# A change to a kernel

A Trainium2 kernel in raw Bass. Each change is traced through the code before it is run; then its result is given, and at the end why.

## The inputs

From the reference program:

~~~python
D_MODEL = 2048
BATCH = 1
SEQ = 512
DEPTH = 2
D_MIX = D_MODEL
SSD_WIDTH = D_MIX // 2
SSD_HEAD_DIM = 64
SSD_HEADS = SSD_WIDTH // SSD_HEAD_DIM
SSD_GROUPS = 2
SSD_STATE = 128
SSD_CONV = 4
SSD_CHUNK = 128
SSD_CONV_DIM = SSD_WIDTH + 2 * SSD_GROUPS * SSD_STATE
CFM_WIDTH = D_MIX // 4
CFM_KERNEL = 31
ATT_WIDTH = D_MIX // 4
ATT_HEAD_DIM = 64
ATT_V_DIM = 2 * ATT_HEAD_DIM
ATT_HEADS = ATT_WIDTH // ATT_V_DIM
Q_BLOCK = 128
ROPE_THETA = 10000.0
EPS = 1e-6
SPLIT_SIZES = (
    SSD_WIDTH,
    SSD_CONV_DIM,
    SSD_HEADS,
    CFM_WIDTH,
    CFM_WIDTH,
    CFM_WIDTH,
    ATT_HEADS * 2 * ATT_HEAD_DIM,
    ATT_HEADS * 2 * ATT_HEAD_DIM,
    ATT_HEADS * ATT_V_DIM,
    ATT_WIDTH,
)
D_IN = 6160
DEPTH_2 = 1
PLE_DIM = 256
ATT_HEADS_2 = 16
ATT_HD = 64
ATT_W = ATT_HEADS_2 * ATT_HD
ROT_DIM = ATT_HD // 4
ROPE_THETA_2 = 500000.0
DILATION_CFG = ((128, 1), (512, 4), (2048, 16))
HG_HEADS = 8
HG_DK = 128
HG_DV = 128
HG_W = HG_HEADS * HG_DV
HG_CHUNK = 64
def setup_inputs(seed=0):
    out = dict(first_inputs(seed))
    for name, value in second_inputs(seed + 1).items():
        if name != "x":
            out[name + "_2"] = value
    return out
def setup_inputs(seed=0):
    import zlib
    import numpy as np
    out = dict(_drawn_inputs(seed))
    spreads = {}
    factors = {'norm_w': 3.254,
     'ssd_conv_b': 3.446,
     'ssd_norm_w': 5.198,
     'cfm_conv_b': 8.0,
     'cfm_ln_w': 8.0,
     'cfm_ln_b': 8.0,
     'att_q_norm_w': 8.0,
     'att_k_norm_w': 8.0,
     'att_lambda_q1': 2.686,
     'att_lambda_k1': 4.326,
     'att_lambda_q2': 5.711,
     'att_lambda_k2': 8.0,
     'att_subln_w': 8.0,
     'lb_fwd_2': 64.0,
     'lb_bwd_2': 64.0,
     'ssd_d': 8.0,
     'g_pre_2': 5.572,
     'g_post_2': 8.0,
     'g_hg_2': 8.0,
     'g_ple_2': 7.817}
    for name, (base, spread) in spreads.items():
        noise = np.random.default_rng([zlib.crc32(name.encode()), seed]).standard_normal(out[name].shape)
        drawn = base * np.exp(spread * noise) if base else spread * noise
        out[name] = __import__('jax').numpy.asarray(drawn.astype(out[name].dtype))
    for name, factor in factors.items():
        out[name] = (out[name] * factor).astype(out[name].dtype)
    return out
~~~

## The kernel

This version passes the check below. Parts that the changes do not touch are left out, as marked.

~~~python
import math
from contextlib import ExitStack
import numpy as np
import concourse.bass as bass
from concourse import mybir
F32 = mybir.dt.float32
F32R = mybir.dt.float32r
I32 = mybir.dt.int32
ALU = mybir.AluOpType
ACT = mybir.ActivationFunctionType
AX = mybir.AxisListType
P = 128
T = 512
D = 2048
KT = D // P
NC = T // P
DEPTH = 2
EPS = 1e-6
SSD_W, SSD_H, SSD_HD = 1024, 16, 64
# ... lines 20 to 29 left out
    at, out = 0, {}
# ... lines 31 to 48 left out
class Signal:
    def __init__(self, sem, when, step):
        self.sem, self.step, self.value, self.when = sem, step, 0, when
    def inc(self, *event):
        self.value += self.step
        if event:
            self.when[event] = self.value
        return self.sem, self.step
    def mark(self, *event):
        self.when[event] = self.value
    def at(self, *event):
        return self.sem, self.when.get(event, 1)
    def now(self):
        return self.sem, self.value
# ... lines 63 to 65 left out
class Signals:
    def __init__(self, ctx, nc, when):
        def signal(name, step=1):
            return Signal(ctx.enter_context(nc.semaphore(f"s_{name}")), when.setdefault(name, {}), step)
        self.unit, self.pe, self.act, self.dve = signal("unit"), signal("pe"), signal("act"), signal("dve")
        self.hi, self.lo = signal("hi"), signal("lo")
        self.piece = [[signal(f"piece{b}{n}", 16) for n in range(PIECES)] for b in range(2)]
        self.half = [signal(f"half{n}", 16) for n in "qk"]
        self.raw = [signal(f"raw{b}", 16) for b in range(2)]
        self.con, self.con1, self.par, self.wd, self.pos, self.p = (signal(n, 16) for n in ("con", "con1", "par", "wd", "pos", "p"))
        self.par2 = signal("par2", 16)
        self.acs, self.abc, self.xs = (signal(n, 16) for n in ("acs", "abc", "xs"))
        self.wpp, self.out = ([signal(f"{n}{b}", 16) for b in range(2)] for n in ("wpp", "out"))
# ... lines 79 to 84 left out
def band_after(i):
    return ([(n, 2, i + 1) for n in ("bq", "bk", "bv", "bg")] if i < 7
# ... lines 87 to 89 left out
def _numbered():
    names = []
    for l in range(DEPTH):
# ... lines 93 to 101 left out
        names += [("wo", l, j) for j in range(KT)]
    for i in range(8):
        names += [(n, 2, i) for n in ("bq", "bk", "bv", "bg")]
    names += [(n, 2, 0) for n in ("hf", "hb", "hq", "hv")]
    for j in range(8):
        names += rec_after(j)
    names += [("wo", 2, j) for j in range(KT)] + [("pg", 2, j) for j in range(KT)]
    return {name: u for u, name in enumerate(names)}
UNIT = _numbered()
N_UNITS = len(UNIT)
# ... lines 112 to 118 stand in the diff
        n, l, j = name
        b = u % 2
        if n == "wo":
            b = ((0, 1, 4, 5) if l < DEPTH else (0, 1, 6, 7))[j % 4]
        elif name in UNSCALED and FIRST[l].index(name) >= 2:
            b = {2: 4, 3: 2}[FIRST[l].index(name)]
        bank[u], last[u], held[b] = b, held.get(b), u
    return bank, last
BANK, LAST = _banks()
PAIRS = [(names[n], names[n + 1]) for names in FIRST.values() for n in (0, 2)]
PAIRS += [(("wo", l, KT - 2), ("wo", l, KT - 1)) for l in range(DEPTH)]
PAIRED = frozenset(UNIT[pair[0]] for pair in PAIRS)
# ... lines 131 to 135 left out
CS16 = [slice(k * P, (k + 1) * P) for k in range(KT)]
M31 = CFM_K - 1
CS = [slice(c * P, (c + 1) * P) for c in range(NC)]
# ... lines 139 to 141 left out
def par2(m, name, j=0, n=1):
    return m.par2[:, PAR2[name] + j:PAR2[name] + j + n]
def gain(m, stage):
    return par1(m, "norm_w", 0, KT) if stage < DEPTH else par2(m, "g_pre", 0, KT)
def cols(t, table, name, n):
    return t[:, table[name]:table[name] + n]
def chunks(ap):
    return ap.rearrange("p (c n) -> p c n", n=P)
def flat(ap):
    return ap.rearrange("p a n -> p (a n)")
def halves(ap, row, h, step):
    return bass.AP(ap.tensor, ap.offset + row * T, [ap.ap[0], [2 * h, T // (2 * h)], [step * T + h, 2], [1, h]])
class Memory:
    def __init__(self, ctx, nc):
        self.nc, self.at = nc, (nc.sbuf_base + 31) // 32 * 32
        big = self.tile
        self.xT = big("xT", [P, KT, T])
        self.y = self.xT
        self.h_hi, self.h_lo = big("h_hi", [P, KT, T], F32R), big("h_lo", [P, KT, T], F32R)
# ... lines 161 to 164 left out
        self.ident, self.ones, self.tri = (cols(self.con, CON, n, P) for n in ("ident", "ones", "tri"))
        self.pick = cols(self.con, CON, "pick", SSD_H)
        self.sumsq, self.newton = big("sumsq", [P, T]), big("newton", [P, T])
        self.raw_m = [big(f"raw{n}", [P, MARGIN + T]) for n in range(5)]
        self.raw = [r[:, MARGIN:] for r in self.raw_m]
        self.par1, self.par2 = big("par1", [P, NPAR1]), big("par2", [P, NPAR2])
        self.rs_ssd = big("rs_ssd", [P, T])
        self.lqk, self.lam = big("lqk", [P, 2]), big("lam", [P, 4])
        self.lb, self.one_lb, self.less_lb = (big(n, [P, 2, 8]) for n in ("lb", "one_lb", "less_lb"))
        self.bank = [ctx.enter_context(nc.psum_tensor(f"bank{b}", [P, T], F32)) for b in range(8)]
        self.base = self.at
        self.at = SBUF_END - 4 * NCON1
# ... lines 177 to 180 left out
        self.band, self.rec, self.last = Banded(self), Recurrent(self), Last(self)
# ... lines 182 to 189 left out
        self.at = self.base
# ... lines 191 to 195 left out
        self.sq = [m.bank[6 + b] for b in range(2)]
# ... lines 197 to 200 left out
        self.rs, self.tmp = m.rs_ssd, m.raw[4]
# ... lines 202 to 213 left out
        m.at = m.norm.end
# ... lines 215 to 226 left out
        self.mu, self.rs, self.tmp = t("mu"), t("rs"), t("tmp")
# ... lines 228 to 236 left out
        m.at = m.cfm.uc_end
        self.wT = [t(f"wT{b}", [P, NC, P]) for b in range(2)]
        m.at = m.cfm.end
# ... lines 240 to 245 left out
class Out:
    def __init__(self, m):
        t = m.stage("out")
        self.sq = [m.bank[2 + b] for b in range(2)]
# ... lines 250 to 255 left out
        m.at = m.norm.end
# ... lines 257 to 268 left out
        self.kd, self.cum = [t(f"kd{b}", [P, 2, T]) for b in range(2)], t("cum", [P, 2, NC, P + 1])
        self.th = [t(f"th{b}") for b in range(2)]
        self.lq, self.lk = [t(f"lq{b}") for b in range(2)], [t(f"lk{b}") for b in range(2)]
        weights = t("weights", [P, NC * (T + P)])
        self.am = [weights[:, c * T:(c + 1) * T] for c in range(NC)]
        self.diag = weights[:, :].rearrange("p (c n) -> p c n", n=T + P)
        self.g2, self.small, self.near = t("g2", [P, 2, 2]), t("small", [P, 6, P]), t("near", [P, P])
        self.gz, self.lev = t("gz"), t("lev", [P, NLEV])
class Last:
# ... lines 278 to 290 stand in the diff
    t, bank = nc.tensor, m.bank
    pe, act, dve = s.pe, s.act, s.dve
    def leave(*name):
        pe.mark("fence", *name)
    def begin(u):
        if LAST[u] is not None:
            t.wait_ge(*(dve if LAST[u] in BY_DVE else act).at("evac", LAST[u]))
    def tiles(u, lo, hi):
        b = u % 2
        for k in range(lo, hi):
            if k % (KT // PIECES) == 0:
                t.wait_ge(*s.lo.at(u, k // (KT // PIECES)))
            for w, h in ((m.w_lo[b], m.h_hi), (m.w_hi[b], m.h_lo), (m.w_hi[b], m.h_hi)):
                mm = t.matmul(bank[BANK[u]][:, :], w[:, CS16[k]], h[:, k, :], start=(k == 0 and w is m.w_lo[b]),
                              stop=(k == KT - 1 and w is m.w_hi[b] and h is m.h_hi))
        if hi == KT:
            mm.then_inc(*s.unit.inc(u))
        return mm
    def unit(name, part=0, parts=1):
        u, size = UNIT[name], KT // parts
        if part == 0:
            begin(u)
        tiles(u, part * size, part * size + size)
    def quarters(names, lo, hi):
        for k in range(lo, hi):
            unit(names[k // 4], k % 4, 4)
    def behind(names, stage, lo, hi, free=None):
        us = [UNIT[name] for name in names]
        if lo == 0:
            for u in us:
                begin(u)
        for k in range(lo, hi):
            if stage is not None:
                t.wait_ge(*dve.at("h_lo", stage, k))
            for u in us:
                mm = tiles(u, k, k + 1)
            if k < KT - 1 and (free is not None or k % 4 == 3):
                mm.then_inc(*pe.inc("free", free, k))
            if k < KT - 1 and k % 4 == 3:
                pe.mark("piece", us[0], k // 4)
    def mean_square(*name):
        t.matmul(bank[2][:, :], m.ones, m.sumsq[:, :], start=True, stop=True).then_inc(*pe.inc("ms", *name))
    def turn_x():
        t.wait_ge(*s.con.at("con"))
        for b in range(4):
            t.wait_ge(*s.x[b].at("x"))
            for k in range(4):
                n = 4 * b + k
                if b:
                    t.wait_ge(*act.at("turned", n - 4))
# ... lines 341 to 344 left out
        t.wait_ge(*dve.at("sumsq", "x", KT - 1))
        mean_square("norm", 0)
    def norm(stage):
        behind(FIRST[stage][0:2], ("raw", stage), 0, 4)
        t.wait_ge(*dve.at("sumsq", stage - 1, KT - 1))
        mean_square("norm", stage)
        behind(FIRST[stage][0:2], ("raw", stage), 4, KT)
    def ssd(l):
# ... lines 353 to 360 left out
        t.wait_ge(*dve.at("ms", "norm", l))
# ... lines 362 to 366 left out
        t.matmul(bank[5][:, 0:2], m.ones[0:64, :], m.lqk[0:64, :], start=True, stop=True).then_inc(*pe.inc("lam", l))
# ... lines 368 to 586 left out
    def banded():
# ... lines 588 to 598 left out
        def scores(n):
# ... lines 600 to 603 left out
            for hh in range(2):
                r = slice(64 * hh, 64 * hh + 64)
                t.matmul(bank[4 + hh][:, :], q.qk[0][r, CS[qb]], q.qk[1][r, :], start=True, stop=True).then_inc(
# ... lines 607 to 647 left out
    def recurrent():
        q = m.rec
        leave("rec")
        def values_in(j):
            t.wait_ge(*act.at("evac", UNIT["hv", 2, j]))
# ... lines 653 to 692 left out
        def finish(j):
            t.wait_ge(*act.at("osq", 3, j))
            t.matmul(bank[7][:, :], m.ones, q.th[0][:, :], start=True, stop=True).then_inc(*pe.inc("ms", "rec", j))
        for j in range(8):
# ... lines 697 to 726 left out
            elif j < 7:
# ... lines 728 to 733 left out
            elif j < 7:
# ... lines 735 to 740 left out
            elif j < 7:
# ... lines 742 to 748 left out
            elif j < 7:
# ... lines 750 to 756 left out
        behind((("wo", 2, 0), ("wo", 2, 1)), ("out", 2), 0, KT)
    def last():
        q = m.last
        leave("last")
        for j in range(2, 8):
            unit(("wo", 2, j))
        t.wait_ge(*s.p.at("p"))
        for k in range(2):
            for c in range(NC):
                mm = t.transpose(bank[2 + k][:, CS[c]], q.pin[:, c, CS[k]], m.ident)
# ... lines 767 to 800 stand in the diff
            norm(l)
        ssd(l)
        conformer(l)
        attention(l)
        out_product(l)
    norm(2)
    banded()
    recurrent()
    last()
def scalar_engine(nc, io, m, s):
    a, bank = nc.scalar, m.bank
    pe, act, dve = s.pe, s.act, s.dve
    def fence(*name):
        act.mark("fence", *name)
        a.wait_ge(*pe.at("fence", *name))
        a.wait_ge(*dve.at("fence", *name))
    def evac(name, dst):
        u = UNIT[name]
        a.wait_ge(*s.unit.at(u))
        a.wait_ge(*act.now())
        a.activation(dst, bank[BANK[u]][:, :], ACT.Copy).then_inc(*act.inc("evac", u))
    def rstd(dst, tmp, *name):
        a.wait_ge(*dve.at("ms", *name))
        a.wait_ge(*act.now())
        a.activation(dst, tmp, ACT.Abs_reciprocal_sqrt).then_inc(*act.inc("rs", *name))
    def silu_parts(src, half, th, *name):
        a.wait_ge(*act.now())
        a.activation(half, src, ACT.Copy, scale=0.5).then_inc(*act.inc())
        a.wait_ge(*act.now())
        a.activation(th, src, ACT.Tanh, scale=0.5).then_inc(*act.inc("silu", *name))
    def keep_x(stage, j):
        if j % 4 == 3:
            at = slice(j - 3, j + 1)
            a.dma_start(io["xs"][at, :, :].rearrange("a p n -> p a n"), m.xT[:, at, :]).then_inc(*s.xs.inc("x", stage))
    def fetch_x(stage):
        for n in range(4):
            at = slice(4 * n, 4 * n + 4)
            a.wait_ge(*dve.at("h_lo", ("out", stage), 4 * n + 3))
            a.dma_start(m.xT[:, at, :], io["xs"][at, :, :].rearrange("a p n -> p a n")).then_inc(*s.xr[n].inc(stage))
    def round_y(stage, lo, hi):
        a.wait_ge(*act.now())
        a.activation(flat(m.h_hi[:, lo:hi, :]), flat(m.y[:, lo:hi, :]), ACT.Copy).then_inc(*act.inc("h_hi", stage, lo))
    def raw_hi(stage, j, src):
        a.wait_ge(*act.now())
        a.activation(m.h_hi[:, j, :], src, ACT.Copy, scale=gain(m, stage)[:, j:j + 1]).then_inc(*act.inc("h_hi", ("raw", stage), j))
    def turn_x():
        a.dma_start(m.con[:, :], io["con"]).then_inc(*s.con.inc("con"))
        a.dma_start(m.par1[:, :], io["par1"][0, :, :]).then_inc(*s.par.inc(0))
        a.wait_ge(*s.par.at(0))
        for n in range(KT):
            a.wait_ge(*pe.at("xt", n))
            a.wait_ge(*act.now())
            a.activation(m.xT[:, n, :], bank[2 + n % 4][:, :], ACT.Copy).then_inc(*act.inc("x", n))
            raw_hi(0, n, bank[2 + n % 4][:, :])
            if n >= 2:
                a.wait_ge(*dve.at("sumsq", "x", n - 2))
            a.wait_ge(*act.now())
            a.activation(m.first.sq[n % 2][:, :], bank[2 + n % 4][:, :], ACT.Square).then_inc(*act.inc("turned", n))
            if n == 4:
                a.dma_start(m.ssd.wd[:, :, :], io["wdt"][0, :, :, :]).then_inc(*s.wd.inc(0))
        for n in range(KT):
            keep_x(0, n)
        a.dma_start(m.con1[:, :], io["con1"]).then_inc(*s.con1.inc("con1"))
        a.dma_start(m.par2[:, :], io["par2"]).then_inc(*s.par2.inc(2))
    def norm(stage, lo, hi):
        q = m.norm
        for j in range(lo, hi):
            a.wait_ge(*dve.at("y", stage, j))
            a.wait_ge(*(pe.at("free", stage, j) if j < KT - 1 else s.unit.at(UNIT[FIRST[stage][3]])))
            a.wait_ge(*act.now())
            a.activation(m.h_hi[:, j, :], q.y[:, j, :], ACT.Copy).then_inc(*act.inc("h_hi", stage, j))
    def ssd(l):
# ... lines 873 to 879 left out
        a.activation(q.parts[:, :], bank[3][:, :], ACT.Copy).then_inc(*act.inc("dt_parts", l))
# ... lines 881 to 886 left out
        a.activation(z, z, ACT.Exp, scale=-1.0).then_inc(*act.inc("dt_z", l))
# ... lines 888 to 906 left out
        a.dma_start(io["acs"], cs).then_inc(*s.acs.inc(l))
# ... lines 908 to 912 left out
        a.activation(q.tok[:, :, :, :].rearrange("p a c h -> p (a c h)"), bank[3][:, 0:3 * NC * SSD_H],
                     ACT.Copy).then_inc(*act.inc("tok", l))
        for g in range(2):
            a.wait_ge(*pe.at("bt", l, g))
            a.wait_ge(*act.now())
            a.activation(q.btok[:, g, :, :], chunks(bank[2][:, :]), ACT.Copy).then_inc(*act.inc("btok", l, g))
        evac(("z", l, 4), m.raw[3])
        fence("decays", l)
        def load_decays(n):
            j = n // 2 + n % 2 * 4
            a.dma_start(q.abc[:, :, :], io["acs"][2 * j:2 * j + 2, :].partition_broadcast(P)).then_inc(*s.abc.inc(l, n))
# ... lines 924 to 928 left out
        def open_z(i, g):
            a.wait_ge(*dve.at("xs", l, i, g))
            a.wait_ge(*act.at("evac", UNIT["z", l, i + 4 * g]))
            silu_parts(m.raw[2 * g + 1], q.half[:, :], q.th[:, :], "z", l, i, g)
        def decay(i, g):
# ... lines 934 to 945 left out
            a.activation(q.dec[:, :, :], q.dec[:, :, :], ACT.Exp, scale=-1.0).then_inc(*act.inc("dec", l, i, g))
# ... lines 947 to 953 left out
        def square_y(i, g):
# ... lines 955 to 958 left out
            a.activation(q.ysq[:, :], m.y[:, i + 4 * g, :], ACT.Square).then_inc(*act.inc("ysq", l, i, g))
# ... lines 960 to 988 left out
    def conformer(l):
        q = m.cfm
        fence("cfm", l)
        def gate(c):
# ... lines 993 to 1051 left out
        for at in (0, 64):
            for dst, src in ((at, at + 32), (at + 32, at)):
                a.dma_start(q.tq[n][dst:dst + 32, :], q.uq[n][src:src + 32, :]).then_inc(*s.half[n].inc("att", l, h))
    def attention(l):
# ... lines 1056 to 1061 left out
        def gate(h):
# ... lines 1063 to 1235 left out
    def recurrent():
        q = m.rec
        fence("rec")
        a.dma_start(q.lev[:, :], io["con3"]).then_inc(*s.con.inc("con3"))
        def gates(j):
            if j:
                a.wait_ge(*dve.at("fk", j - 1))
            for d, of in enumerate(("hf", "hb")):
                a.wait_ge(*act.at("evac", UNIT[of, 2, j]))
                a.wait_ge(*act.now())
                a.activation(q.gx[:, d, :], m.raw[d], ACT.Sigmoid).then_inc(*act.inc("sigmoid", j))
        def open_gate(j):
# ... lines 1248 to 1251 left out
            a.activation(m.sumsq[:, :], m.raw[4], ACT.Tanh, scale=0.5).then_inc(*act.inc("silu", "hg", j))
        def open_query(j):
            if j:
                a.wait_ge(*dve.at("silu", "hq", j - 1))
            a.wait_ge(*act.at("evac", UNIT["hq", 2, j]))
            a.wait_ge(*act.now())
            a.activation(m.rs_ssd[:, :], m.raw[2], ACT.Tanh, scale=0.5).then_inc(*act.inc("silu", "hq", j))
# ... lines 1259 to 1264 left out
        def values_in(j):
            a.wait_ge(*pe.at("vt", 3, j))
            a.wait_ge(*act.now())
            a.activation(q.vtok[:, :, :], chunks(bank[2][:, :]), ACT.Copy).then_inc(*act.inc("vtok", 3, j))
        def far(j):
# ... lines 1270 to 1275 left out
            a.activation(chunks(q.ex[1][:, 0, :]), f[:, :, inc], ACT.Exp).then_inc(*act.inc("far0", j))
# ... lines 1277 to 1282 left out
            a.activation(chunks(q.ex[1][:, 1, :]), g[:, :, exc], ACT.Exp).then_inc(*act.inc("far3", j))
            a.wait_ge(*act.now())
            a.activation(q.g2[:, :, :], q.cum[:, :, 1:3, P], ACT.Exp).then_inc(*act.inc("far4", j))
        def near(j):
            a.wait_ge(*dve.at("near", j))
            for x in range(0, P, 32):
                a.wait_ge(*act.now())
                a.activation(q.diag[x:x + 32, :, x:x + 32], q.near[x:x + 32, :].rearrange("p (c n) -> p c n", n=32),
                             ACT.Copy).then_inc(*act.inc("near", j))
        def far_small(j):
# ... lines 1293 to 1295 left out
            for n, (src, f1) in enumerate(((Q(0, 2), w[0]), (Q(0, 3), w[1]), (q.small[:, 1, :], w[0]), (Q(1, 0), w[2]),
                                           (Q(1, 1), w[3]), (q.small[:, 3, :], w[3]))):
                a.wait_ge(*act.now())
                a.activation(q.small[:, n, :], src, ACT.Copy, scale=f1).then_inc(*act.inc("q2", j))
        def decays(j, n):
            h, ex = HALVES[n], q.ex[n % 2]
            a.wait_ge(*dve.at("diff", j, n))
            for half, scale in ((0, -1.0), (1, 1.0)):
                at = ex[:, :, :].rearrange("p r (m x) -> p r m x", x=2 * h)[:, :, :, half * h:half * h + h]
                a.wait_ge(*act.now())
                a.activation(at, at, ACT.Exp, scale=scale).then_inc(*act.inc("decay", j, n))
        def gather(j):
            a.wait_ge(*pe.at("level", j, 7))
            for c in range(NC):
                a.wait_ge(*act.now())
                a.activation(q.am[c], bank[3 + c][:, :], ACT.Copy).then_inc(*act.inc("am", j))
        def output(j):
            a.wait_ge(*pe.at("o", 3, j))
            a.wait_ge(*act.now())
            a.activation(m.y[:, 8 + j, :], bank[2][:, :], ACT.Copy).then_inc(*act.inc("oT", 3, j))
# ... lines 1316 to 1318 left out
            a.activation(q.th[0][:, :], m.y[:, 8 + j, :], ACT.Square).then_inc(*act.inc("osq", 3, j))
        def rstd_ln(j):
            a.wait_ge(*dve.at("ms", "rec", j))
            a.wait_ge(*act.now())
            a.activation(q.th[0][:, :], q.th[1][:, :], ACT.Ln).then_inc(*act.inc())
        def rstd_exp(j):
            a.wait_ge(*act.now())
            a.activation(q.th[0][:, :], q.th[0][:, :], ACT.Exp, scale=-0.5).then_inc(*act.inc("rs", "rec", j))
# ... lines 1327 to 1383 left out
        rstd_exp(7)
        round_y(stage, 4, 8)
        a.wait_ge(*dve.at("gated", 3, 6))
        round_y(stage, 8, 12)
        round_y(stage, 12, KT - 1)
        a.wait_ge(*dve.at("gated", 3, 7))
        round_y(stage, KT - 1, KT)
        fetch_x(2)
    def last():
# ... lines 1393 to 1451 stand in the diff
        conformer(l)
        attention(l)
        out_product(l)
    banded()
    recurrent()
    last()
def vector_engine(nc, m, s):
    v, bank = nc.vector, m.bank
    pe, act, dve = s.pe, s.act, s.dve
    def fence(*name):
        dve.mark("fence", *name)
        v.wait_ge(*pe.at("fence", *name))
        v.wait_ge(*act.at("fence", *name))
    def rstd_sum(tmp, src, scale, *name):
        v.wait_ge(*dve.now())
        v.tensor_scalar(tmp, src, scale, EPS, ALU.mult, ALU.add).then_inc(*dve.inc("ms", *name))
    def rstd(dst, tmp, *name):
        v.wait_ge(*act.at("rs", *name))
        v.wait_ge(*dve.now())
        v.tensor_tensor(m.newton[:, :], dst, dst, ALU.mult).then_inc(*dve.inc())
        v.wait_ge(*dve.now())
        v.scalar_tensor_tensor(m.newton[:, :], m.newton[:, :], -0.5, tmp, ALU.mult, ALU.mult).then_inc(*dve.inc())
        v.wait_ge(*dve.now())
        v.scalar_tensor_tensor(dst, m.newton[:, :], 1.5, dst, ALU.add, ALU.mult).then_inc(*dve.inc("rstd", *name))
        v.wait_ge(*dve.now())
    def add_square(sq, *name):
        v.wait_ge(*dve.now())
        v.tensor_tensor(m.sumsq[:, :], m.sumsq[:, :], sq, ALU.add).then_inc(*dve.inc(*name))
    def zero_sumsq():
        v.wait_ge(*dve.now())
        v.memset(m.sumsq[:, :], 0.0).then_inc(*dve.inc())
    def silu(dst, half, th, *name):
        v.wait_ge(*act.at("silu", *name))
        v.wait_ge(*dve.now())
        v.scalar_tensor_tensor(dst, th, 1.0, half, ALU.add, ALU.mult).then_inc(*dve.inc("silu", *name))
    def low(stage, j, src):
        v.wait_ge(*act.at("h_hi", stage, j))
        v.wait_ge(*dve.now())
        v.tensor_tensor(m.h_lo[:, j, :], src, m.h_hi[:, j, :].bitcast(F32), ALU.subtract).then_inc(
            *dve.inc("h_lo", stage, j))
    def low_flat(stage, lo, hi):
        v.wait_ge(*act.at("h_hi", stage, lo))
        v.wait_ge(*dve.now())
        v.tensor_tensor(flat(m.h_lo[:, lo:hi, :]), flat(m.y[:, lo:hi, :]), flat(m.h_hi[:, lo:hi, :]).bitcast(F32), ALU.subtract).then_inc(
# ... lines 1496 to 1498 left out
    def turn_x():
# ... lines 1500 to 1504 left out
        for n in range(KT):
            raw_low(0, n)
            v.wait_ge(*act.at("turned", n))
            add_square(m.first.sq[n % 2][:, :], "sumsq", "x", n)
    def raw_low(stage, j):
        v.wait_ge(*act.at("h_hi", ("raw", stage), j))
# ... lines 1511 to 1513 left out
    def root(stage):
        q = m.norm
        v.wait_ge(*pe.at("ms", "norm", stage))
# ... lines 1517 to 1524 left out
    def scaled_units(stage, lo, hi):
        for n in range(lo, hi):
# ... lines 1527 to 1529 left out
            v.tensor_tensor(m.raw[n], bank[BANK[u]][:, :], m.norm.rs[:, :], ALU.mult).then_inc(*dve.inc("evac", u))
# ... lines 1531 to 1533 left out
    def ssd(l):
# ... lines 1535 to 1546 left out
        def conv(x, w, b, *name):
            v.wait_ge(*dve.now())
            v.tensor_scalar(q.acc[:, :], x[:, 0:T], w(0), b, ALU.mult, ALU.add).then_inc(*dve.inc())
            for k in range(1, SSD_K):
                v.wait_ge(*dve.now())
                v.scalar_tensor_tensor(q.acc[:, :], x[:, k:k + T], w(k), q.acc[:, :], ALU.mult, ALU.add).then_inc(
# ... lines 1553 to 1561 left out
        v.tensor_tensor(u, bank[3][0:SSD_H, :], m.norm.rs[0:SSD_H, :], ALU.mult).then_inc(*dve.inc())
        v.wait_ge(*dve.now())
        v.tensor_scalar(u, u, m.par1[0:SSD_H, PAR1["dt_bias"]:PAR1["dt_bias"] + 1], None, ALU.add).then_inc(*dve.inc("dt_u", l))
# ... lines 1565 to 1571 left out
        v.tensor_scalar(w1, z, 1.0, None, ALU.add).then_inc(*dve.inc("dt_w", l))
# ... lines 1573 to 1586 left out
        v.tensor_tensor(w1, w1, dt, ALU.add).then_inc(*dve.inc())
        v.wait_ge(*dve.now())
        v.tensor_tensor(ln, ln, dt, ALU.add).then_inc(*dve.inc())
# ... lines 1590 to 1599 left out
        v.scalar_tensor_tensor(dt, u, 0.0, ln, ALU.max, ALU.add).then_inc(*dve.inc())
# ... lines 1601 to 1694 left out
        for n, at in enumerate(order):
# ... lines 1696 to 1792 left out
    def attention(l):
# ... lines 1794 to 1825 left out
        def gate(h):
# ... lines 1827 to 1832 left out
            v.scalar_tensor_tensor(y, y, 0.5, q.uq[b][:, :], ALU.mult, ALU.mult).then_inc(*dve.inc("gated", l, h))
        def scaled(lo):
            for j in range(lo, lo + 4):
                v.wait_ge(*dve.now())
                v.scalar_tensor_tensor(m.y[:, j, :], m.y[:, j, :], par1(m, "ssd_norm_w", j), m.rs_ssd[:, :], ALU.mult,
                                       ALU.mult).then_inc(*dve.inc("yn", l, j))
# ... lines 1839 to 1882 left out
            v.tensor_tensor(m.xT[:, j, :], bank[BANK[u]][:, :], m.xT[:, j, :], ALU.add).then_inc(*dve.inc("evac", u))
# ... lines 1884 to 1986 left out
    def recurrent():
# ... lines 1988 to 1991 left out
        def gates(j):
            v.wait_ge(*act.at("sigmoid", j))
            for d in range(2):
                v.wait_ge(*dve.now())
                v.tensor_scalar(q.kd[j % 2][:, d, :], q.gx[:, d, :], m.less_lb[:, d, j:j + 1], m.one_lb[:, d, j:j + 1],
                                ALU.mult, ALU.add).then_inc(*dve.inc("kd", j))
        def twice_silu(dst, src, th, *name):
            v.wait_ge(*act.at("silu", *name))
            v.wait_ge(*dve.now())
            v.scalar_tensor_tensor(dst, th, 1.0, src, ALU.add, ALU.mult).then_inc(*dve.inc("silu", *name))
# ... lines 2002 to 2005 left out
        def sums(j):
# ... lines 2007 to 2009 left out
            for d in range(2):
                for c in range(NC):
                    v.wait_ge(*dve.now())
                    v.tensor_tensor_scan(q.cum[:, d, c, 1:P + 1], m.ones, q.gx[:, d, CS[c]], 0.0, ALU.mult,
                                         ALU.add).then_inc(*dve.inc())
        def rest(j):
# ... lines 2016 to 2019 left out
            v.tensor_tensor(chunks(gx[:, 1, :]), ftot, f[:, :, inc], ALU.subtract).then_inc(*dve.inc("frest", j))
            v.wait_ge(*dve.now())
            v.tensor_tensor(chunks(gx[:, 0, :]), gtot, g[:, :, exc], ALU.subtract).then_inc(*dve.inc("grest", j))
# ... lines 2023 to 2038 left out
        def level(j, n):
# ... lines 2040 to 2051 left out
            else:
                v.wait_ge(*dve.now())
                v.tensor_tensor(q.lk[b][:, :], kd[:, 0, :], kd[:, 1, :], ALU.add).then_inc(*dve.inc("lev", j, n))
        def blocks(j):
# ... lines 2056 to 2064 left out
            v.tensor_reduce(q.near[:, :], q.small[:, :, :].rearrange("p l x -> p x l"), AX.X, ALU.add).then_inc(*dve.inc("near", j))
        def mean(j):
            v.wait_ge(*pe.at("ms", "rec", j))
            rstd_sum(q.th[1][:, :], bank[7][:, :], 0.25 / P, "rec", j)
        def finish(j):
# ... lines 2070 to 2072 left out
            v.scalar_tensor_tensor(y, y, par2(m, "g_hg"), q.th[0][:, :], ALU.mult, ALU.mult).then_inc(*dve.inc("o", 3, j))
        def gate(j):
# ... lines 2075 to 2077 left out
            v.scalar_tensor_tensor(y, y, 0.25, q.gz[:, :], ALU.mult, ALU.mult).then_inc(*dve.inc("gated", 3, j))
# ... lines 2079 to 2084 left out
        for j in range(7):
# ... lines 2086 to 2098 left out
            sums(j + 1)
# ... lines 2100 to 2113 left out
        gate(5)
# ... lines 2115 to 2118 left out
        gate(6)
# ... lines 2120 to 2122 left out
        low_flat(stage, 2, 4)
        mean(7)
        low_flat(stage, 4, 8)
        finish(7)
        gate(7)
        low_flat(stage, 8, 12)
        low_flat(stage, 12, KT - 1)
        low(stage, KT - 1, m.y[:, KT - 1, :])
    def last():
        q = m.last
# ... lines 2133 to 2182 stand in the diff
        conformer(l)
        attention(l)
        out_product(l)
    banded()
    recurrent()
    last()
def pool_engine(nc, m, s):
    g = nc.gpsimd
    def split(u, n):
        b, part = u % 2, slice(n * PIECE, (n + 1) * PIECE)
        g.tensor_scalar(m.w_hi[b][:, part], m.w_raw[b][:, part], 1.0, 1.0, ALU.mult, ALU.mult).then_inc(*s.hi.inc(u, n))
        g.wait_ge(*s.hi.at(u, n))
        g.tensor_tensor(m.w_lo[b][:, part], m.w_raw[b][:, part], m.w_hi[b][:, part].bitcast(F32), ALU.subtract).then_inc(
            *s.lo.inc(u, n))
# ... lines 2197 to 2201 left out
    while u < N_UNITS:
# ... lines 2203 to 2205 left out
        for n in range(PIECES):
            if u - 2 in PAIRED and n < PIECES - 1:
                g.wait_ge(*s.pe.at("piece", u - 2, n))
            elif n == 0 or u - 2 in PAIRED:
                g.wait_ge(*s.unit.at(us[-1] - 2))
            for b in us:
                split(b, n)
        u += len(us)
def sync_engine(nc, io, m, s):
    for n in range(PIECES):
        part = io["x"][:, n * 4 * P:(n + 1) * 4 * P].rearrange("(c p) d -> p c d", p=P)
        nc.sync.dma_start(m.first.xin[n][:, :, :], part).then_inc(*s.x[n].inc("x"))
        for u in range(2):
            at = slice(n * PIECE, (n + 1) * PIECE)
            nc.sync.dma_start(m.w_raw[u][:, at], io["wall"][u, :, at]).then_inc(*s.piece[u][n].inc("w"))
    for u in range(2, N_UNITS):
# ... lines 2222 to 2227 stand in the diff
        sync_engine(nc, io, m, s)
        pool_engine(nc, m, s)
        tensor_engine(nc, m, s)
        scalar_engine(nc, io, m, s)
        vector_engine(nc, m, s)
def _constants():
    f = np.float32
    eye = np.eye(P, dtype=f)
    i = np.arange(P)
    blk = ((i[:, None] // 64) == (i[None, :] // 64)).astype(f) / f(64)
# ... lines 2238 to 2244 left out
    con = np.concatenate([eye, np.ones((P, P), f), tri, pick], 1)
# ... lines 2246 to 2267 left out
def _layout(a):
# ... lines 2269 to 2322 left out
    par2 = np.concatenate([cols(a[n][0]) for n in ("g_pre_2", "g_post_2", "g_ple_2", "g_hg_2")] +
# ... lines 2324 to 2327 left out
def kernel(**inputs):
# ... lines 2329 to 2333 left out
    def program(when):
        nc = bacc.Bacc("TRN2", target_bir_lowering=False, num_devices=1, dynamic_dma_scratch_size=1024)
        io = {n: nc.dram_tensor(f"in_{n}", v.shape, mybir.dt.from_np(v.dtype), kind="ExternalInput").ap()
              for n, v in arrays.items()}
        io["out"] = nc.dram_tensor("out", (T, D), F32, kind="ExternalOutput").ap()
        io["xs"] = nc.dram_tensor("x_scratch", (KT, P, T), F32).ap()
        io["acs"] = nc.dram_tensor("acs_scratch", (SSD_H, T), F32).ap()
# ... lines 2341 to 2347 left out
~~~

## The check

Each version is built for the chip and then run in the instruction-level simulator with its race detector on. The run must end, and the outputs must be finite and agree with the reference within bounds. A version can fail by a data race, a semaphore race, a deadlock, NaN or inf, wrong values, a read of memory that it has not written, or a refusal by the build. The simulator fills memory that was never written with NaN and refuses most reads of bytes that still belong to an earlier tile.

## Change 1, to the kernel above

~~~diff
--- before.py
+++ after.py
@@ -112,7 +112,7 @@
 FIRST = {l: [("bc", l, v) for v in range(4)] for l in range(DEPTH)}
 FIRST[2] = [(n, 2, 0) for n in ("bq", "bk", "bv", "bg")]
 UNSCALED = [name for names in FIRST.values() for name in names]
-BY_DVE = frozenset(u for name, u in UNIT.items() if name[0] == "wo" or name in UNSCALED)
+BY_DVE = frozenset(u for name, u in UNIT.items() if (name[0] == "wo" and name[1] < DEPTH) or name in UNSCALED)
 def _banks():
     bank, last, held = {}, {}, {}
     for name, u in UNIT.items():
@@ -278,13 +278,24 @@
     def __init__(self, m):
         t = m.stage("last")
         self.z = t("z", [P, KT, T])
-        self.sq, self.yo = [m.bank[4 + b] for b in range(2)], [t(f"yo{b}") for b in range(4)]
+        self.yo = t("yo", [P, 4, T])
+        self.early = t("early", [P, 8, T])
+        self.pin = self.early[:, 0:4, 0:2 * P]
         self.rs, self.tmp = t("rs"), m.raw[4]
+        self.sums, self.root, self.step = (t(n, [P, 2 * NC]) for n in ("sums", "root", "step"))
+        self.sq = [m.bank[4 + b] for b in range(2)]
         self.pT = m.raw[0:2]
-        self.w = [m.raw[2 + b][:, 0:2 * P].rearrange("p (k n) -> p k n", k=2) for b in range(2)]
-        self.rows = [t(f"rows{b}", [P, NC, 4 * P]) for b in range(2)]
-        self.pin = self.rows[1][:, :, 0:2 * P]
-        self.final = self.yo
+        self.w = [self.yo[:, 2 * b:2 * b + 2, :] for b in range(2)]
+        self.gate = [self.yo[:, b, :] for b in range(2)]
+        self.gained = [self.yo[:, 2 + b, :] for b in range(2)]
+        self.e = [self.early[:, j, :] for j in range(8)] + [self.z[:, 3, :], m.raw[2], m.raw[3], self.z[:, 7, :]]
+        self.e += [m.rs_ssd[:, :], m.newton[:, :], m.raw[4], self.rs[:, :]]
+    def turned(self, j):
+        return self.z[:, j // 4:KT:4, j % 4 * P:j % 4 * P + P]
+EARLY_BANK = (3, 6, 7)
+FREED_BY = {8: 3, 11: 7, 13: 0, 14: 0, 15: KT - 1}
+def product_bank(j):
+    return EARLY_BANK[j % 3] if j < 8 else 2 + j % 2
 def ssd_after(l, i):
     return [(n, l, j) for j in (i + 1, i + 5) for n in ("x", "z")] if i < 3 else [("a", l, 0), ("g", l, 0)]
 def tensor_engine(nc, m, s):
@@ -767,34 +778,56 @@
             mm.then_inc(*pe.inc("pt", k))
         for j in range(8, KT):
             unit(("wo", 2, j))
-        leave("post")
-        t.wait_ge(*dve.at("sumsq", 2, KT - 1))
-        t.wait_ge(*act.at("pT", 0))
-        mean_square("post")
-        pair = (("pg", 2, 0), ("pg", 2, 1))
-        behind(pair, "post", 0, KT)
-        for j in range(KT):
-            b = j % 2
-            if j >= 2:
-                unit(("pg", 2, j))
-                t.wait_ge(*dve.at("gated", j - 2))
-            t.wait_ge(*s.wpp[b].at(j))
+        def product(j):
+            bk = product_bank(j)
+            if j % 4 == 0:
+                t.wait_ge(*s.wpp[j // 4 % 2].at(j // 4))
             if j == 0:
                 t.wait_ge(*act.at("pT", 1))
+            elif j < 3:
+                t.wait_ge(*act.at("evac", UNIT["wo", 2, 13 + j]))
+            elif j == 8:
+                t.wait_ge(*dve.at("ms", "post"))
+            else:
+                t.wait_ge(*act.at("e", j - 2 if j > 9 else j - 3))
             for k in range(2):
-                mm = t.matmul(bank[2 + b][:, :], q.w[b][:, k, :], q.pT[k], start=(k == 0), stop=(k == 1))
+                mm = t.matmul(bank[bk][:, :], q.w[j // 4 % 2][:, k, CS[j % 4]], q.pT[k], start=(k == 0), stop=(k == 1))
             mm.then_inc(*pe.inc("wpp", j))
-        leave("ple")
+        def turn_back(k):
+            t.wait_ge(*(act.at("turned", "x", k - 2) if k >= 2 else act.at("e", 7 - 2 * k)))
+            for c in range(NC):
+                mm = t.transpose(bank[6 + k % 2][:, CS[c]], m.xT[:, k, CS[c]], m.ident)
+            mm.then_inc(*pe.inc("turned", "x", k))
+        def turn_gated(j):
+            t.wait_ge(*act.at("gained", j))
+            if j < 2:
+                t.wait_ge(*act.at("turned", "x", KT - 2 + j))
+            else:
+                t.wait_ge(*act.at("turned", "z", j - 2))
+            for c in range(NC):
+                mm = t.transpose(bank[6 + j % 2][:, CS[c]], q.gained[j % 2][:, CS[c]], m.ident)
+            mm.then_inc(*pe.inc("turned", "z", j))
+        product(0)
+        product(1)
+        t.wait_ge(*dve.at("sumsq", 2, KT - 1))
+        mean_square("post")
+        for j in range(2, 8):
+            product(j)
+        for k in range(KT):
+            behind((("pg", 2, 0), ("pg", 2, 1)), "post", k, k + 1)
+            turn_back(k)
+            if k % 2:
+                product(8 + k // 2)
+        for j in range(2, KT):
+            unit(("pg", 2, j), 0, 2)
+            turn_gated(j - 2)
+            unit(("pg", 2, j), 1, 2)
+        turn_gated(KT - 2)
         t.wait_ge(*dve.at("sumsq", 3, KT - 1))
-        mean_square("ple")
-        for j in range(KT):
-            b = j % 4
-            t.wait_ge(*dve.at("final", j))
-            if j >= 4:
-                t.wait_ge(*act.at("rows", j - 4))
-            for c in range(NC):
-                mm = t.transpose(bank[b][:, CS[c]], q.final[b][:, CS[c]], m.ident)
-            mm.then_inc(*pe.inc("final", j))
+        for c in range(NC):
+            mm = t.matmul(bank[2][:, 2 * c:2 * c + 2], m.sumsq[:, CS[c]], m.ones[:, 0:2], start=True, stop=True)
+        mm.then_inc(*pe.inc("ms", "ple"))
+        turn_gated(KT - 1)
     turn_x()
     for l in range(DEPTH):
         if l:
@@ -1393,59 +1426,93 @@
         q = m.last
         fence("last")
         a.dma_start(q.pin, io["p"].rearrange("(c p) d -> p c d", p=P)).then_inc(*s.p.inc("p"))
-        def load_wpp(j):
-            a.dma_start(q.w[j % 2], io["wpp"][:, :, j * P:(j + 1) * P]).then_inc(*s.wpp[j % 2].inc(j))
+        def load_wpp(n):
+            a.dma_start(q.w[n % 2], io["wpp"][:, :, n * T:(n + 1) * T]).then_inc(*s.wpp[n % 2].inc(n))
+        def root_table():
+            a.activation(q.step[:, :], m.ones[:, 0:2 * NC], ACT.Abs_reciprocal_sqrt).then_inc(*act.inc())
+        def keep_product(j):
+            a.wait_ge(*pe.at("wpp", j))
+            if j in FREED_BY:
+                a.wait_ge(*dve.at("x", FREED_BY[j]))
+            a.wait_ge(*act.now())
+            a.activation(q.e[j], bank[product_bank(j)][:, :], ACT.Copy).then_inc(*act.inc("e", j))
+        def post_hi(j):
+            a.wait_ge(*dve.at("x", j))
+            a.wait_ge(*act.now())
+            a.activation(m.h_hi[:, j, :], m.xT[:, j, :], ACT.Copy).then_inc(*act.inc("h_hi", "post", j))
+        def turned_x(j):
+            a.wait_ge(*pe.at("turned", "x", j))
+            a.wait_ge(*act.now())
+            a.activation(m.xT[:, j, :], bank[6 + j % 2][:, :], ACT.Copy).then_inc(*act.inc("turned", "x", j))
+        def turned_z(j):
+            a.wait_ge(*pe.at("turned", "z", j))
+            a.wait_ge(*act.now())
+            a.activation(q.turned(j), chunks(bank[6 + j % 2][:, :]), ACT.Copy).then_inc(*act.inc("turned", "z", j))
         load_wpp(0)
         load_wpp(1)
         for j in range(KT):
+            u = UNIT["wo", 2, j]
             if j == 8:
                 for k in range(2):
                     a.wait_ge(*pe.at("pt", k))
                     a.wait_ge(*act.now())
                     a.activation(q.pT[k], bank[2 + k][:, :], ACT.Copy).then_inc(*act.inc("pT", k))
-            a.wait_ge(*dve.at("evac", UNIT["wo", 2, j]))
+            if j == KT - 1:
+                root_table()
+            a.wait_ge(*s.unit.at(u))
             if j >= 2:
                 a.wait_ge(*dve.at("sumsq", 2, j - 2))
             a.wait_ge(*act.now())
-            a.activation(q.sq[j % 2][:, :], q.z[:, j, :], ACT.Square).then_inc(*act.inc("zsq", j))
-        fence("post")
+            a.activation(q.sq[j % 2][:, :], bank[BANK[u]][:, :], ACT.Square).then_inc(*act.inc("zsq", j))
+            a.wait_ge(*act.now())
+            a.activation(q.z[:, j, :], bank[BANK[u]][:, :], ACT.Copy, scale=par2(m, "g_post", j)).then_inc(*act.inc("evac", u))
+        keep_product(0)
+        keep_product(1)
         rstd(q.rs[:, :], q.tmp, "post")
-        for j in range(KT):
-            a.wait_ge(*dve.at("x", j))
-            a.wait_ge(*act.now())
-            a.activation(m.h_hi[:, j, :], m.xT[:, j, :], ACT.Copy).then_inc(*act.inc("h_hi", "post", j))
+        keep_product(2)
+        keep_product(3)
+        load_wpp(2)
+        post_hi(0)
+        keep_product(4)
+        post_hi(1)
+        keep_product(5)
+        keep_product(6)
+        post_hi(2)
+        keep_product(7)
+        load_wpp(3)
+        for j in range(3, KT):
+            post_hi(j)
+            turned_x(j - 3)
+            if j % 2 == 0:
+                keep_product(6 + j // 2)
+        turned_x(KT - 3)
+        turned_x(KT - 2)
+        keep_product(KT - 2)
+        turned_x(KT - 1)
+        keep_product(KT - 1)
         for j in range(KT):
             b, u = j % 2, UNIT["pg", 2, j]
+            if j >= 3:
+                turned_z(j - 3)
             if j >= 2:
                 a.wait_ge(*dve.at("gated", j - 2))
             a.wait_ge(*s.unit.at(u))
             a.wait_ge(*act.now())
-            a.activation(q.yo[b][:, :], bank[u % 2][:, :], ACT.Sigmoid).then_inc(*act.inc("evac", u))
+            a.activation(q.gate[b], bank[u % 2][:, :], ACT.Sigmoid).then_inc(*act.inc("evac", u))
             a.wait_ge(*dve.at("gated", j))
             if j >= 2:
                 a.wait_ge(*dve.at("sumsq", 3, j - 2))
             a.wait_ge(*act.now())
-            a.activation(q.sq[b][:, :], q.z[:, j, :], ACT.Square).then_inc(*act.inc("psq", j))
-            if j + 2 < KT:
-                a.wait_ge(*pe.at("wpp", j))
-                load_wpp(j + 2)
-        fence("ple")
-        rstd(q.rs[:, :], q.tmp, "ple")
-        for j in range(KT):
-            b = j % 4
-            a.wait_ge(*pe.at("final", j))
-            a.wait_ge(*act.now())
-            if j >= 8 and b == 0:
-                a.wait_ge(*s.out[j // 4 % 2].at(j // 4 - 2))
-            a.activation(q.rows[j // 4 % 2][:, :, CS[b]], bank[b][:, :].rearrange("p (c d) -> p c d", c=NC), ACT.Copy).then_inc(
-                *act.inc("rows", j))
-            if b == 3:
-                lo, hi = (j - 3) * P, (j + 1) * P
-                a.wait_ge(*act.now())
-                a.dma_start(io["out"][:, lo:hi].rearrange("(c p) d -> p c d", p=P), q.rows[j // 4 % 2][:, :, :]).then_inc(
-                    *s.out[j // 4 % 2].inc(j // 4))
-        for b in range(2):
-            a.wait_ge(*s.out[b].now())
+            a.activation(q.sq[b][:, :], q.e[j], ACT.Square).then_inc(*act.inc("psq", j))
+            if j >= 2:
+                a.wait_ge(*pe.at("turned", "z", j - 2))
+            a.wait_ge(*act.now())
+            a.activation(q.gained[b], q.e[j], ACT.Copy, scale=par2(m, "g_ple", j)).then_inc(*act.inc("gained", j))
+        turned_z(KT - 3)
+        root_table()
+        rstd(q.root[:, :], q.sums[:, :], "ple")
+        turned_z(KT - 2)
+        turned_z(KT - 1)
     turn_x()
     for l in range(DEPTH):
         ssd(l)
@@ -2133,50 +2200,48 @@
         fence("last")
         zero_sumsq()
         for j in range(KT):
-            u, b = UNIT["wo", 2, j], j % 2
-            v.wait_ge(*s.unit.at(u))
-            v.wait_ge(*dve.now())
-            v.tensor_copy(q.z[:, j, :], bank[BANK[u]][:, :]).then_inc(*dve.inc("evac", u))
             v.wait_ge(*act.at("zsq", j))
-            add_square(q.sq[b][:, :], "sumsq", 2, j)
-        fence("post")
+            add_square(q.sq[j % 2][:, :], "sumsq", 2, j)
         v.wait_ge(*pe.at("ms", "post"))
         rstd_sum(q.tmp, bank[2][:, :], 1.0 / D, "post")
         rstd(q.rs[:, :], q.tmp, "post")
-        def scaled(j, gain):
-            v.wait_ge(*dve.now())
-            v.scalar_tensor_tensor(q.z[:, j, :], q.z[:, j, :], par2(m, gain, j), q.rs[:, :], ALU.mult, ALU.mult).then_inc(
-                *dve.inc())
-            v.wait_ge(*dve.now())
         for j in range(KT + 1):
             if j < KT:
-                scaled(j, "g_post")
+                v.wait_ge(*act.at("evac", UNIT["wo", 2, j]))
+                v.wait_ge(*dve.now())
+                v.tensor_tensor(q.z[:, j, :], q.z[:, j, :], q.rs[:, :], ALU.mult).then_inc(*dve.inc())
                 if j % 4 == 0:
                     v.wait_ge(*s.xr[j // 4].at(2))
                 v.wait_ge(*dve.now())
                 v.tensor_tensor(m.xT[:, j, :], m.xT[:, j, :], q.z[:, j, :], ALU.add).then_inc(*dve.inc("x", j))
             if j:
                 low("post", j - 1, m.xT[:, j - 1, :])
+        v.wait_ge(*pe.at("ms", "post"))
         zero_sumsq()
         for j in range(KT):
-            b, u = j % 2, UNIT["pg", 2, j]
-            v.wait_ge(*act.at("evac", u))
-            v.wait_ge(*pe.at("wpp", j))
-            v.wait_ge(*dve.now())
-            v.tensor_tensor(q.z[:, j, :], bank[2 + b][:, :], q.yo[b][:, :], ALU.mult).then_inc(*dve.inc("gated", j))
+            v.wait_ge(*act.at("evac", UNIT["pg", 2, j]))
+            v.wait_ge(*act.at("e", j))
+            v.wait_ge(*dve.now())
+            v.tensor_tensor(q.e[j], q.gate[j % 2], q.e[j], ALU.mult).then_inc(*dve.inc("gated", j))
             v.wait_ge(*act.at("psq", j))
-            add_square(q.sq[b][:, :], "sumsq", 3, j)
-        fence("ple")
+            add_square(q.sq[j % 2][:, :], "sumsq", 3, j)
         v.wait_ge(*pe.at("ms", "ple"))
-        rstd_sum(q.tmp, bank[2][:, :], 1.0 / D, "ple")
-        rstd(q.rs[:, :], q.tmp, "ple")
-        for j in range(KT):
-            b = j % 4
-            scaled(j, "g_ple")
-            if j >= 4:
-                v.wait_ge(*pe.at("final", j - 4))
-            v.wait_ge(*dve.now())
-            v.tensor_tensor(q.final[b][:, :], m.xT[:, j, :], q.z[:, j, :], ALU.add).then_inc(*dve.inc("final", j))
+        rstd_sum(q.sums[:, :], bank[2][:, 0:2 * NC], 1.0 / D, "ple")
+        v.wait_ge(*act.at("rs", "ple"))
+        v.wait_ge(*dve.now())
+        v.tensor_tensor(q.step[:, :], q.root[:, :], q.root[:, :], ALU.mult).then_inc(*dve.inc())
+        v.wait_ge(*dve.now())
+        v.scalar_tensor_tensor(q.step[:, :], q.step[:, :], -0.5, q.sums[:, :], ALU.mult, ALU.mult).then_inc(*dve.inc())
+        v.wait_ge(*dve.now())
+        v.scalar_tensor_tensor(q.root[:, :], q.step[:, :], 1.5, q.root[:, :], ALU.add, ALU.mult).then_inc(*dve.inc())
+        for n in range(KT):
+            c, f = n % NC, n // NC
+            if c == 0:
+                v.wait_ge(*act.at("turned", "z", 4 * f + 3))
+            row = q.z[:, 4 * c + f, :]
+            v.wait_ge(*dve.now())
+            v.scalar_tensor_tensor(chunks(row), chunks(row), q.root[:, 2 * c:2 * c + 1], m.xT[:, 4 * f:4 * f + 4, CS[c]], ALU.mult,
+                                   ALU.add).then_inc(*dve.inc("final", n))
     turn_x()
     for l in range(DEPTH):
         ssd(l)
@@ -2222,6 +2287,13 @@
         b = u % 2
         nc.sync.wait_ge(*s.lo.at(u - 2, PIECES - 1))
         nc.sync.dma_start(m.w_raw[b][:, :], io["wall"][u, :, :]).then_inc(*s.raw[b].inc(u))
+    for f in range(NC):
+        nc.sync.wait_ge(*s.dve.at("final", 4 * f + 3))
+        at = slice(f * T, (f + 1) * T)
+        nc.sync.dma_start(io["out"][:, at].rearrange("(c p) d -> p c d", p=P), m.last.z[:, f:KT:4, :]).then_inc(
+            *s.out[f % 2].inc(f))
+    for b in range(2):
+        nc.sync.wait_ge(*s.out[b].now())
 def build(nc, io, when):
     with ExitStack() as ctx:
         m, s = Memory(ctx, nc), Signals(ctx, nc, when)
~~~

### Trace

1. The hunks in order.
- Hunk 1: `BY_DVE` loses `("wo", 2, j)`, so `begin` waits on `act` for those units.
- Hunk 2, `Last`: `yo` becomes one [P,4,T] tile that also serves as `w`, `gate` and `gained`. `early` [P,8,T] is added, with `pin` inside it. `e` is 16 homes spread over `early`, `z[3]`, `z[7]`, `raw[2..4]`, `rs_ssd`, `newton` and `rs`. There are small tiles `sums`, `root` and `step`, and tables for banks 3, 6, 7 and then 2/3.
- Hunk 3, TensorE: `product`, `turn_back` and `turn_gated`, interleaved with the pg units; the token-major mean goes into bank 2.
- Hunk 4, ScalarE: evacuates wo itself, keeps products, turns x and z back.
- Hunk 5, VectorE: post-norm without gain, gating in `e`, an [P,8] root, final rows in `z`.
- Hunk 6, sync: four output DMAs on `s.out`.

2. Space. Old: z 32768, four yo 8192, rs 2048, rows 16384. New: z 32768, yo 8192, early 16384, rs 2048, three tiles of 32 bytes. Growth is 96 bytes per partition. The limit line is left out; growth this small is not pursued.

3. wo evacuation. ScalarE waits `s.unit.at(u)`, squares the bank into bank 4/5, then copies it with `scale=par2(m, "g_post", j)` into `z[j]` and increments `evac`. TensorE reuses banks 0, 1, 6, 7 four units later. For wo 4, `begin` waits act evac of wo 0, which follows the square through `act.now()`, so both reads are done. pg 0 waits for the last holder of its bank, again on act. Bank 4/5 rewrite at j waits `sumsq 2, j-2`. The square is of the unscaled product and the gain is applied separately, so the mean is the right one. `raw_hi` already uses a [P,1] scale with Copy on this engine, and stage 2 takes it from `par2`.

4. Product banks.
- j=0: bank 3 after `pT 1`.
- j=1: bank 6 after evac wo 14 (14%4=2 gives bank 6).
- j=2: bank 7 after wo 15.
- j=3..7: banks 3, 6, 7, 3, 6 after e 0..4, each the previous holder of that bank.
- j=8: bank 2 after `dve ms post`, the read of the mean.
- j=9: bank 3 after e 6, and product 6 was in bank 3.
- j=10..15: after e j-2.

`turn_back(0)` takes bank 6 after e 7 and `turn_back(1)` bank 7 after e 5. Those are the last products in those banks. The condition `7 - 2 * k` is right.

5. Weights. `w[0]` is yo 0..1, `w[1]` is yo 2..3. `load_wpp(2)` comes after `keep_product(3)`, which waited `pe wpp 3`, so products 0..3 have finished reading. `load_wpp(3)` follows `keep_product(7)` likewise. Product 8 waits `wpp[0]` at 32, product 12 `wpp[1]` at 32; each second DMA is issued only after its first has been waited for, so no count is shared. `gate` and `gained` overwrite yo only after `keep_product(15)`, behind product 15.

6. Is any home in `e` taken early? `early[0..3]` held `pin`; ScalarE waited both `pt` before copying pT, so the transposes are complete. e 8 = z 3 waits `x 3`, e 11 = z 7 waits `x 7`: both after the add that reads the row. e 13 = newton and e 14 = raw[4] wait `x 0`, which is after `rstd` on VectorE. e 15 = rs waits `x 15`, after the last multiply by rs. raw[2], raw[3] and rs_ssd are last used before `fence("last")`. pT sits in raw[0..1], disjoint.

7. Deadlock in the post loop. ScalarE order: keep 2, 3, hi 0, keep 4, hi 1, keep 5, 6, hi 2, keep 7, then hi 3, turned_x 0, hi 4, turned_x 1, keep 8. TensorE: products 2..7, then k=0, turn 0, k=1, turn 1, product 8, k=2. Products 5, 6, 7 need e 2, 3, 4, all earlier on ScalarE. `x 3` on VectorE follows `low(1)`, needing hi 1 only.

Middle, k=8: turn 8 needs turned_x 6, which ScalarE issues at j=9 after hi 9. VectorE's x 9 needs low 7, needing hi 7. Product 12 at k=9 needs e 10, kept at j=8.

End: k=15 needs turned_x 13 and product 15 needs e 13 (j=14). ScalarE ends with turned_x 13, 14, keep 14, turned_x 15, keep 15, matching TensorE. No cycle.

8. xT rewritten in place. `turned_x(k)` overwrites xT[k] after `pe turned x k`. That transpose follows `behind(k)`, which waited `h_lo post k`, VectorE's last read of the untransposed column; ScalarE's own read is earlier under `act.now()`. Closed.

9. pg loop. TensorE at j runs half a unit, `turn_gated(j-2)`, the other half. The transpose goes to bank 6/7 while the open sum is in bank 0/1, so its `first_mm` clears other bits only; the Trainium skill's PSUM page limits the cleared zone to the bank written.

For j=5, ScalarE issues turned_z 2, then waits unit 5. turn_gated(2) ran inside unit 4, needing gained 2 and turned z 0 (ScalarE j=3). turn_gated(3), inside unit 5, needs gained 3 and turned z 1 (ScalarE j=4). gained 5 needs pe turned z 3, done before unit 5 finishes.

End: turn_gated(14) needs turned z 12, issued at j=15. The mean needs sumsq 3,15, from psq 15. turn_gated(15) needs turned z 13, which ScalarE issues before it waits for `ms ple`. It closes. turn_gated(0) and (1) wait turned x 14 and 15, the holders of banks 6 and 7.

10. z as destination. `turned(j)` writes z[j//4], +4, +8, +12. j=0..11 touches rows with index%4 of 0, 1, 2. z 3 and z 7 are touched only from j=12, issued at ScalarE j=15, after gained 8 and 11. z's old contents were consumed before gating began.

11. Final layout. The bank block c holds tokens of chunk c by 128 features, so `turned(j)` puts token 128c+p, feature 128j+d at z[p, 4c+f, (j%4)*128+d]. `final` uses row 4c+f, xT[:, 4f:4f+4, CS[c]] and root column 2c: same tokens and features, [P,4,128] each. The mean matmul `sumsq[:, CS[c]]` against ones gives one sum per token in columns 2c, 2c+1; eight columns are written and eight read. Each has start=True on disjoint columns and no later accumulation. Bank 2 was freed by e 14. The Newton step mirrors `rstd`. Output takes z[:, f:KT:4], correct.

12. `root_table` has no `act.now()` wait. Its target `step` is otherwise only written by VectorE after `act rs ple`; the rstd there waits `act.now()`, so the table write is complete. Could its increment stand in for turned_z(13)'s? The Trainium skill says ScalarE's queue is strict FIFO, though it does not state completion order for ScalarE in so many words. Pool's `lo` increments, which cross engines, likewise lack a self-wait between pieces. A small residue stays.

13. Output DMAs. sync waits `final 4f+3`; every final waits `dve.now()`, so all four rows are written. Two DMAs share each `s.out`, but the only wait is for the total 32. Final reads of xT are covered by act turned z, later than all turned x. Dropped fences: zeroing sumsq still waits `pe ms post`.

14. Weighing: no fault found. The riskiest new access is the scattered `e` homes overwriting `newton`, `tmp`, `rs` and z rows; `a.wait_ge(*dve.at("x", FREED_BY[j]))` closes it. Residual doubt is in the unwaited table load and the lines left out. The forecast is a pass.

Verdict before the run: it passes the check (chance of passing: 85 in 100).

### Result

The version passed the check. It also gave the right result on a Trainium2 chip.

## Why change 1 passed

A near version deadlocked:

~~~text
DeadlockException: Deadlock detected!
simulate(): machine quiescent with 41 timeline(s) still parked — deadlock:
  core 0 I-18590: parked on SemWait { wait: SyncWait { sync_type: semaphore, id: 102, ant_name: Some("s_act"), wait_mode: sem_ge_imm, wait_value: Some(1432), wait_reg: None }, receive_overhead_ns: 29 }
  core 0 I-23779: parked on SemWait { wait: SyncWait { sync_type: semaphore, id: 103, ant_name: Some("s_dve"), wait_mode: sem_ge_imm, wait_value: Some(2206), wait_reg: None }, receive_overhead_ns: 4 }
  core 0 I-29736: parked on SemWait { wait: SyncWait { sync_type: semaphore, id: 102, ant_name: Some("s_act"), wait_mode: sem_ge_
~~~

From that version to this one:

~~~diff
--- before.py
+++ after.py
@@ -289,9 +289,10 @@
         self.gate = [self.yo[:, b, :] for b in range(2)]
         self.gained = [self.yo[:, 2 + b, :] for b in range(2)]
-        self.e = [self.early[:, j, :] for j in range(8)] + [self.z[:, 4 * j + 3, :] for j in range(4)]
-        self.e += [m.raw[2], m.raw[3], m.rs_ssd[:, :], m.newton[:, :]]
+        self.e = [self.early[:, j, :] for j in range(8)] + [self.z[:, 3, :], m.raw[2], m.raw[3], self.z[:, 7, :]]
+        self.e += [m.rs_ssd[:, :], m.newton[:, :], m.raw[4], self.rs[:, :]]
     def turned(self, j):
         return self.z[:, j // 4:KT:4, j % 4 * P:j % 4 * P + P]
 EARLY_BANK = (3, 6, 7)
+FREED_BY = {8: 3, 11: 7, 13: 0, 14: 0, 15: KT - 1}
 def product_bank(j):
     return EARLY_BANK[j % 3] if j < 8 else 2 + j % 2
@@ -1432,8 +1433,6 @@
         def keep_product(j):
             a.wait_ge(*pe.at("wpp", j))
-            if 8 <= j < 12:
-                a.wait_ge(*dve.at("x", 4 * j - 29))
-            elif j == KT - 1:
-                a.wait_ge(*dve.at("rstd", "post"))
+            if j in FREED_BY:
+                a.wait_ge(*dve.at("x", FREED_BY[j]))
             a.wait_ge(*act.now())
             a.activation(q.e[j], bank[product_bank(j)][:, :], ACT.Copy).then_inc(*act.inc("e", j))
~~~

The easiest place to break was the choice of homes in `e`. A home still in use makes `keep_product` wait on VectorE, and ScalarE then issues no later `post_hi`. VectorE's `x j` comes after `low` of j-2, which needs `h_hi` of j-2.

In the near version `e[10]` was z row 11, so `keep_product(10)`, called at j=8 after `post_hi(8)`, waited for `x` 4*10-29 = 11. That needs `low` 9 and so `post_hi(9)`, which stands behind the same wait in ScalarE's program. The code makes this cycle certain. Product 11 would have wanted `x` 15 at j=10, but is not reached. The message shows a wait parked on `s_dve` at 2206 and two on `s_act`, one at 1432 and one whose value is cut off. This fits ScalarE waiting on VectorE and VectorE on ScalarE, but the message names no engine. If instruction numbers follow the order of the calls in `build`, the wait at 1432 is TensorE's and VectorE's is the one cut off.

Here 9 and 10 go to `m.raw[2]` and `m.raw[3]`, which need no entry. `FREED_BY = {8: 3, 11: 7, 13: 0, 14: 0, 15: KT - 1}` keeps every wait behind what ScalarE has issued: product 8 at j=4 needs `post_hi(1)`, product 11 at j=10 needs `post_hi(5)`, and product 15 comes after `post_hi(15)`.

The trace in hindsight. The forecast was right. Steps 6 and 7 decided it: who frees each home, and the order of ScalarE against TensorE and VectorE. Step 7 tested the `x 3` dependence but left out the wait of product 11 on `x` 7, the kind that stopped the near version; it closes, because `x` 7 needs only `post_hi(5)`. Step 6's remark that raw[2], raw[3] and rs_ssd are last used before the fence rests partly on left-out lines. The result settles, for this run, the doubt of step 12 about the table load without its own wait, and the space judged in step 2 without the limit line.

To carry over. When results are parked in buffers that another engine must first free, compare the index in each wait with what the waiting engine has already issued at that call; the freeing step may need work that stands behind the wait.
